# A change to a kernel

A Trainium2 kernel in raw Bass. Each change is traced through the code before it is run; then its result is given, and at the end why.

## The inputs

From the reference program:

~~~python
D_MODEL = 1024
BATCH = 1
SEQ = 512
DEPTH = 1
CHUNK = 64
BAND_PREV = 8
BAND = (BAND_PREV + 1) * CHUNK
REL_CLIP = 256
N_REL = REL_CLIP + CHUNK
W_A = D_MODEL // 2
HEAD_A = 64
H_A = W_A // HEAD_A
W_B = D_MODEL // 2
HEAD_B = 64
H_B = W_B // HEAD_B
DECAY_LORA = 64
A_LORA = 64
GATE_LORA = 128
D_FF = 4 * D_MODEL
ATT_COLS = 3 * W_A
RWKV_COLS = 3 * W_B + DECAY_LORA + A_LORA + GATE_LORA
GATE_COLS = 2 * D_MODEL
IN_COLS = ATT_COLS + RWKV_COLS + GATE_COLS
RMS_EPS = 1e-6
GN_EPS = HEAD_B * 1e-5
NEG_INF = -1e30
DEPTH_2 = 2
N_EVEN = (DEPTH_2 + 1) // 2
N_ODD = DEPTH_2 // 2
MIX_WIDTH = D_MODEL
HALF = MIX_WIDTH // 2
ML_HEADS = 4
ML_HD = HALF // ML_HEADS
ML_CHUNK = 64
FOX_HEADS = 8
FOX_HD = HALF // FOX_HEADS
FOX_QBLOCK = 128
SSM_HEADDIM = 64
SSM_HEADS = HALF // SSM_HEADDIM
SSM_GROUPS = 2
SSM_HPG = SSM_HEADS // SSM_GROUPS
SSM_STATE = 128
SSM_CONV = 4
SSM_CHUNK = 128
SSM_CONV_CH = HALF + 2 * SSM_GROUPS * SSM_STATE
POOL_WINDOWS = (2, 4, 8, 16)
FFN_CONV = 3
def setup_inputs(seed=0):
    out = dict(first_inputs(seed))
    for name, value in second_inputs(seed + 1).items():
        if name != "x":
            out[name + "_2"] = value
    return out
def setup_inputs(seed=0):
    import zlib
    import numpy as np
    out = dict(_drawn_inputs(seed))
    spreads = {}
    factors = {'ev_ml_norm_2': 8.0,
     'od_conv_b_2': 8.0,
     'od_d_skip_2': 8.0,
     'od_ssm_norm_2': 8.0,
     'od_pool_b_2': 8.0,
     'od_pool_scale_2': 2.824,
     'ffn_conv_b_2': 6.562}
    for name, (base, spread) in spreads.items():
        noise = np.random.default_rng([zlib.crc32(name.encode()), seed]).standard_normal(out[name].shape)
        drawn = base * np.exp(spread * noise) if base else spread * noise
        out[name] = __import__('jax').numpy.asarray(drawn.astype(out[name].dtype))
    for name, factor in factors.items():
        out[name] = (out[name] * factor).astype(out[name].dtype)
    return out
~~~

## The kernel

This version passes the check below. Parts that the changes do not touch are left out, as marked.

~~~python
from contextlib import ExitStack
import numpy as np
import concourse.bass as bass
from concourse import mybir
F32 = mybir.dt.float32
F32R = mybir.dt.float32r
BF16 = mybir.dt.bfloat16
I32 = mybir.dt.int32
ALU = mybir.AluOpType
ACT = mybir.ActivationFunctionType
AX_X = mybir.AxisListType.X
P = 128
T = 512
NT = T // P
D = 1024
KD = D // P
HALF = D // 2
KH = HALF // P
HEADS = 8
HD = 64
ML_HEADS = 4
# ... lines 22 to 24 left out
FF1 = 4096 // P
FF2 = 2816 // P
NEG = -1e30
RMS_EPS = 1e-6
LN_EPS = 1e-5
GN_EPS = HD * 1e-5
# ... lines 31 to 46 left out
AT_FIRST, APART = 3, 2
UNIT = 8
RING = 3
SPLIT = 3
# ... lines 51 to 67 left out
    at, out = 0, {}
# ... lines 69 to 74 left out
        self.sem, self.base = sem, 0
    def at(self, n):
        return self.base + n
    def close(self, n):
        self.base += n
class Chain:
    def __init__(self, sem):
        self.sem, self.n = sem, 0
    def mark(self, ins):
        self.n += 1
        ins.then_inc(self.sem, 1)
        return self.n
    def link(self, eng, ins):
        eng.wait_ge(self.sem, self.mark(ins))
class Weights:
# ... lines 90 to 100 left out
    def free(self, ins, signal=None, n=0):
# ... lines 102 to 117 left out
    def round_high(self, act, scalar, upto=None):
        while self.highs < (self.ahead() if upto is None else min(self.ahead(), upto)):
            u = self.highs
            act.wait_ge(self.landed[u % RING], 16 * (u // RING + 1))
            if u >= SPLIT:
                act.wait_ge(*self.release[u - SPLIT])
            scalar.activation(self.split[:, u % SPLIT, 0, :], self.raw[:, u % RING, :],
                              ACT.Copy).then_inc(self.high_done, 1)
            self.highs += 1
# ... lines 127 to 134 left out
class Before:
    def __init__(self, pe, act, dve, pool, high, ready, counts, order=tuple(range(KD))):
        self.order = order
        self.pe, self.act, self.dve, self.pool, self.counts = pe, act, dve, pool, counts
        self.high, self.ready = high, ready
    def count(self, signal):
        return sum(n for sig, n in self.counts if sig is signal)
    def close(self):
        for signal, n in self.counts:
            signal.close(n)
def network(nc, x_t, vectors, constants, rel_rev, stream, bias_line, bias_rows, gate_rows, out_t):
    n_units = stream.shape[0]
    ctx = ExitStack()
    with ctx:
# ... lines 149 to 155 left out
        xs = sb("x_split", [P, 2, KD, T], F32R)
# ... lines 157 to 164 left out
        hidden1 = split_over("hidden1_split", 0, FF1 // 2)
# ... lines 166 to 176 left out
        col = sb("col", [P, 128])
# ... lines 178 to 181 left out
        ps = ctx.enter_context(nc.psum_tensor("ps", [P, 8, T], F32))
        def v(name, i=0, n=1, rows=P):
            a = vec_cols[name][0] + i
            return vec[0:rows, a:a + n]
# ... lines 186 to 188 left out
        ident = c("ident")
        eps_of = {RMS_EPS: c("eps", 0, 1), LN_EPS: c("eps", 1, 1), GN_EPS: c("eps", 2, 1)}
        one = ones[:, 0:1]
        dve_chain = Chain(sem("dve_chain"))
        act_chain = Chain(sem("act_chain"))
        pool_chain = Chain(sem("pool_chain"))
# ... lines 195 to 198 left out
        wts = Weights(raw_units, split_units, [sem(f"unit_landed_{i}") for i in range(RING)], sem("unit_high"),
                      sem("unit_low"), sem("unit_used"), stream, n_units)
        tile_ready = Signal(sem("tile_ready"))
        tile_read = Signal(sem("tile_read"))
        read_act = Signal(sem("tile_read_act"))
        act_out = Signal(sem("act_out"))
        act_out2 = Signal(sem("act_out2"))
        dve_out = Signal(sem("dve_out"))
        dve_out2 = Signal(sem("dve_out2"))
        dve_out3 = Signal(sem("dve_out3"))
        high_out = Signal(sem("high_out"))
        low_out = Signal(sem("low_out"))
# ... lines 211 to 218 left out
        norm_pe = Signal(sem("norm_pe"))
        norm_act = Signal(sem("norm_act"))
        norm_dve = Signal(sem("norm_dve"))
        norm_pool = Signal(sem("norm_pool"))
        norm_high = Signal(sem("norm_high"))
        norm_low = Signal(sem("norm_low"))
        norm_low2 = Signal(sem("norm_low2"))
        side_pe, side_act, side_dve = Signal(sem("side_pe")), Signal(sem("side_act")), Signal(sem("side_dve"))
        V, S, TE, G = nc.vector, nc.scalar, nc.tensor, nc.gpsimd
        def bank(b, a=0, n=T, rows=slice(0, P)):
            return ps[rows, b, a:a + n]
        def tok(k, c0, n=P):
            return slice(c0 * P, c0 * P + n)
        def half(hh):
            return slice(HD * (hh % 2), HD * (hh % 2) + HD)
        def split_product(pe, out, n_k, rhs, signal, n, ready=None, shift=None):
            for k in range(n_k):
                if ready is not None:
                    ready(pe, k)
                high, low = wts.take(pe)
                last = k == n_k - 1
                TE.matmul(out, high, rhs(0, k), start=(k == 0), stop=False)
                TE.matmul(out, high, rhs(1, k), start=False, stop=False)
                ins = TE.matmul(out, low, rhs(0, k), start=False, stop=last and shift is None)
                wts.free(ins, signal if last else None, n)
            if shift is not None:
                ins = shift(pe, out)
            ins.then_inc(signal.sem, 1)
        def first_products(pe, rhs, before):
# ... lines 248 to 250 left out
            def high_part(m, i):
# ... lines 252 to 254 left out
                high, low = weights(m, k)
                TE.matmul(bank(m), high, rhs(0, k), start=(i == 0), stop=False)
                TE.matmul(bank(m), low, rhs(0, k), start=False, stop=False)
            def low_part(m, i):
                k = before.order[i]
                high, _ = weights(m, k)
                return TE.matmul(bank(m), high, rhs(1, k), start=False, stop=(i == UNIT - 1))
            for i in range(UNIT - APART):
                before.high(pe, before.order[i])
                for m in range(AT_FIRST):
                    high_part(m, i)
                before.ready(pe, before.order[i])
                for m in range(AT_FIRST):
                    low_part(m, i)
            for m in range(AT_FIRST):
                for i in range(UNIT - APART, UNIT):
                    if m == 0:
                        before.high(pe, before.order[i])
                    high_part(m, i)
                    if m == 0:
                        before.ready(pe, before.order[i])
                    ins = low_part(m, i)
# ... lines 277 to 283 stand in the diff
                if beside is not None:
                    beside(pe, 1)
            for m in range(0 if before is None else AT_FIRST, n_tiles):
                if m >= 4:
# ... lines 288 to 294 stand in the diff
            u0 = wts.lows
            @block.sync
            def _(sp):
                wts.load(sp)
            @block.gpsimd
            def _(pool):
                if before is not None:
                    wts.subtract_low(pool, G, u0 + 1)
                    before.pool(pool)
                wts.subtract_low(pool, G)
            if act:
                @block.scalar
                def _(a):
                    wts.round_high(a, S)
        def of(t):
            return lambda half, k: t[:, half, k, :]
        def nothing(engine):
            pass
        def xt(t):
            return x[:, t, :]
        def wt(a):
# ... lines 316 to 322 stand in the diff
                    ins = TE.matmul(bank(b, a + i, 1), tile[:, tok(0, i)], one, start=(j == 0),
                                    stop=(j == len(tiles) - 1))
            ins.then_inc(norm_pe.sem, 1)
        def spread_columns(pe, b, at):
            for i in range(NT):
                ins = TE.matmul(bank(b, i * P, P), col[:, at + i:at + i + 1].to_broadcast([P, P]), ident,
                                start=True, stop=True)
            ins.then_inc(norm_pe.sem, 1)
        def factor_pe(pe, squares, dve_n=1):
            column_sums(pe, SUMS, 4, squares)
            pe.wait_ge(norm_dve.sem, norm_dve.at(dve_n))
            spread_columns(pe, FACTOR, 8)
        def factor_act(act, n_pe, eps, mean_of=D):
            act.wait_ge(norm_pe.sem, norm_pe.at(n_pe))
            S.activation(col[:, 8:12], bank(SUMS, 4, 4), ACT.Sqrt, scale=1.0 / mean_of,
                         bias=eps_of[eps]).then_inc(norm_act.sem, 1)
        def factor_dve(dve, n_act):
            dve.wait_ge(norm_act.sem, norm_act.at(n_act))
            V.reciprocal(col[:, 8:12], col[:, 8:12]).then_inc(norm_dve.sem, 1)
        def root_after_linear(act, eps, n_dve):
            act.wait_ge(norm_dve.sem, norm_dve.at(n_dve))
            S.activation(col[:, 8:12], col[:, 4:8], ACT.Sqrt, bias=eps_of[eps]).then_inc(norm_act.sem, 1)
        def squares_after_linear(pe):
            pe.wait_ge(norm_dve.sem, norm_dve.at(0))
            column_sums(pe, SUMS, 4, (w[:, SQ_SUM, :],))
            pe.wait_ge(norm_act.sem, norm_act.at(0))
            column_sums(pe, FACTOR, 4, (w[:, LAST_SQ, :],))
            pe.wait_ge(norm_dve.sem, norm_dve.at(2))
            spread_columns(pe, FACTOR, 8)
        def mean_square_dve(dve):
            square = col[:, 4:8]
            dve.wait_ge(norm_pe.sem, norm_pe.at(1))
            dve_chain.link(dve, V.tensor_scalar(square, bank(SUMS, 4, 4), 1.0 / D, None, ALU.mult))
            dve.wait_ge(norm_pe.sem, norm_pe.at(2))
# ... lines 357 to 359 left out
        def in_pairs(dve, first, second):
            marks = []
            for t in range(KD + 1):
                if t < KD:
                    marks.append(dve_chain.mark(first(t)))
                if t >= 1:
                    dve.wait_ge(dve_chain.sem, marks[t - 1])
                    second(t - 1)
        def subtract_low(eng, src, t, sig):
            eng.tensor_tensor(xs[:, 1, t, :], src, xs[:, 0, t, :].bitcast(F32), ALU.subtract).then_inc(sig.sem, 1)
        def scale_dve(dve, gain, tmp, n_pe):
            def low(t):
                dve.wait_ge(norm_high.sem, norm_high.at(t + 1))
                subtract_low(V, w[:, tmp + t, :], t, norm_low)
            dve.wait_ge(norm_pe.sem, norm_pe.at(n_pe))
            for t in range(KD):
                V.scalar_tensor_tensor(w[:, tmp + t, :], xt(t), v(gain, t), bank(FACTOR), ALU.mult,
                                       ALU.mult).then_inc(norm_dve.sem, 1)
                if t % 2 == 0 and t:
                    low(t - 1)
            low(KD - 1)
        def scale_act(act, tmp, n_dve):
            for t in range(KD):
                act.wait_ge(norm_dve.sem, norm_dve.at(n_dve + t + 1))
                S.activation(xs[:, 0, t, :], w[:, tmp + t, :], ACT.Copy).then_inc(norm_high.sem, 1)
        def scale_pool(pool, tmp):
            for t in range(0, KD, 2):
                pool.wait_ge(norm_high.sem, norm_high.at(t + 1))
                subtract_low(G, w[:, tmp + t, :], t, norm_low2)
        def high_scaled(pe, t):
            pe.wait_ge(norm_high.sem, norm_high.at(t + 1))
        def ready_scaled(pe, t):
            if t:
                pe.wait_ge(norm_low.sem, norm_low.at((t + 1) // 2))
            pe.wait_ge(norm_low2.sem, norm_low2.at(t // 2 + 1))
        def first_norm():
            SQS, SUM, TMP = 30, 38, 40
            def pe(p):
                p.wait_ge(con_landed, 16)
                p.wait_ge(norm_act.sem, norm_act.at(KD))
                p.wait_ge(norm_dve.sem, norm_dve.at(1))
                factor_pe(p, (w[:, SUM, :], w[:, SQS + KD - 1, :]), dve_n=2)
            def act(a):
                for t in range(KD):
                    if t % 2 == 0:
                        a.wait_ge(x_landed[t // 2], 16)
                    S.activation(w[:, SQS + t, :], xt(t), ACT.Square).then_inc(norm_act.sem, 1)
                a.wait_ge(con_landed, 16)
                factor_act(a, 1, RMS_EPS)
                wts.round_high(a, S, 2)
                scale_act(a, TMP, 2)
            def dve(d):
                for t in range(1, KD - 1):
                    d.wait_ge(norm_act.sem, norm_act.at(t + 1))
                    ins = V.tensor_tensor(w[:, SUM, :], w[:, SQS if t == 1 else SUM, :], w[:, SQS + t, :], ALU.add)
                    if t < KD - 2:
                        dve_chain.link(d, ins)
                ins.then_inc(norm_dve.sem, 1)
                factor_dve(d, KD + 1)
                d.wait_ge(vec_landed, 16)
                scale_dve(d, "pre_mix_g", TMP, 2)
            return Before(pe=pe, act=act, dve=dve, pool=lambda p: scale_pool(p, TMP), high=high_scaled,
                          ready=ready_scaled,
                          counts=((norm_pe, 2), (norm_act, KD + 1), (norm_dve, 2 + KD), (norm_high, KD),
                                  (norm_low, KD // 2), (norm_low2, KD // 2)))
        def add_normed(y0, gain):
            def scaled(t):
                return V.scalar_tensor_tensor(w[:, y0 + t, :], w[:, y0 + t, :], v(gain, t), bank(FACTOR), ALU.mult,
                                              ALU.mult)
            def added(t):
# ... lines 430 to 466 stand in the diff
                root_after_linear(a, RMS_EPS, 1)
                for t in range(KD):
                    a.wait_ge(norm_dve.sem, norm_dve.at(t + 3))
                    S.activation(xs[:, 0, t, :], xt(t), ACT.Copy).then_inc(norm_high.sem, 1)
            def dve(d):
                mean_square_dve(d)
                d.wait_ge(norm_pe.sem, norm_pe.at(3))
                in_pairs(d, scaled, added)
            def pool(p):
                for t in range(KD):
                    p.wait_ge(norm_high.sem, norm_high.at(t + 1))
                    subtract_low(G, xt(t), t, norm_low2)
            return Before(pe=squares_after_linear, act=act, dve=dve, pool=pool, high=high_scaled,
                          ready=lambda p, t: p.wait_ge(norm_low2.sem, norm_low2.at(t + 1)),
                          counts=((norm_pe, 3), (norm_act, 1), (norm_dve, KD + 2), (norm_high, KD), (norm_low2, KD)))
        def layer_norm(name, layer, split=True):
            def pe(p):
                p.wait_ge(norm_dve.sem, norm_dve.at(-1))
                column_sums(p, SUMS, 4, (w[:, SQ_SUM, :],))
                p.wait_ge(norm_dve.sem, norm_dve.at(0))
                column_sums(p, MEAN, 4, (w[:, X_SUM, :],))
# ... lines 488 to 494 stand in the diff
                root_after_linear(a, LN_EPS, 2)
                for t in range(KD):
                    b = v(name + "_b", KD * layer + t)
                    a.wait_ge(norm_dve.sem, norm_dve.at(t + 4))
                    if split:
                        S.activation(xs[:, 0, t, :], xt(t), ACT.Identity, bias=b).then_inc(norm_high.sem, 1)
                    S.activation(xt(t), xt(t), ACT.Identity, bias=b).then_inc(norm_act.sem, 1)
            def dve(d):
                mean, var = col[:, 0:4], col[:, 4:8]
# ... lines 504 to 510 stand in the diff
                V.tensor_scalar(var, var, 0.0, None, ALU.max).then_inc(norm_dve.sem, 1)
                factor_dve(d, 1)
# ... lines 513 to 519 stand in the diff
                    V.scalar_tensor_tensor(xt(t), xt(t), v(name + "_g", KD * layer + t), bank(FACTOR), ALU.mult,
                                           ALU.mult).then_inc(norm_dve.sem, 1)
                in_pairs(d, centred, scaled)
            def pool(p):
                for t in range(KD):
                    p.wait_ge(norm_act.sem, norm_act.at(t + 2))
                    p.wait_ge(norm_high.sem, norm_high.at(t + 1))
                    subtract_low(G, xt(t), t, norm_low2)
            counts = ((norm_pe, 5), (norm_act, 1 + KD), (norm_dve, 3 + KD))
            return Before(pe=pe, act=act, dve=dve, pool=pool, high=high_scaled,
                          ready=lambda p, t: p.wait_ge(norm_low2.sem, norm_low2.at(t + 1)),
                          counts=counts + ((norm_high, KD), (norm_low2, KD)) if split else counts)
        def ssm_norm():
            SQS = 28
            dst = odd_split
            def pe(p):
                p.wait_ge(norm_act.sem, norm_act.at(4))
                factor_pe(p, [w[:, SQS + t, :] for t in range(4)])
            def act(a):
                def high(t):
                    S.activation(dst[:, 0, t, :], w[:, YS + t, :], ACT.Copy).then_inc(norm_high.sem, 1)
                for t in range(4):
                    a.wait_ge(dve_out2.sem, dve_out2.at(t + 1))
                    S.activation(w[:, SQS + t, :], w[:, YS + t, :], ACT.Square).then_inc(norm_act.sem, 1)
                high(4)
                high(5)
# ... lines 546 to 551 left out
            def dve(d):
                def low(t, n):
                    d.wait_ge(norm_high.sem, norm_high.at(n))
                    V.tensor_tensor(dst[:, 1, t, :], w[:, YS + t, :], dst[:, 0, t, :].bitcast(F32),
                                    ALU.subtract).then_inc(norm_low.sem, 1)
# ... lines 557 to 559 left out
                d.wait_ge(norm_pe.sem, norm_pe.at(2))
# ... lines 561 to 569 left out
            def high_ready(p, t):
                p.wait_ge(norm_high.sem, norm_high.at(place(t)))
            def ready(p, t):
                p.wait_ge(norm_low.sem, norm_low.at(place(t)))
            return Before(pe=pe, act=act, dve=dve, pool=nothing, high=high_ready, ready=ready,
                          order=(4, 5, 6, 7, 0, 1, 2, 3),
                          counts=((norm_pe, 2), (norm_act, 5), (norm_dve, 5), (norm_high, KD), (norm_low, KD),
                                  (dve_out2, 4)))
        def to_token_major(jobs, read, scaled=None):
            n_banks = 4 * len(jobs)
            @block.tensor
            def _(pe):
                pe.wait_ge(read.sem, read.at(0))
# ... lines 583 to 638 left out
        def stage_qkv():
# ... lines 640 to 663 left out
            def _(act):
                before.act(act)
                for m in range(12):
                    wts.round_high(act, S, m + SPLIT)
                    act.wait_ge(tile_ready.sem, tile_ready.at(m + 1))
                    S.activation(w[:, Q1 + m, :], bank(m % 4), ACT.Copy,
                                 scale=HD ** -0.5 if m < 4 else 1.0).then_inc(read_act.sem, 1)
# ... lines 671 to 696 left out
        def stage_band():
# ... lines 698 to 702 left out
            sums, negs = col[:, 64:96], col[:, 96:128]
            u0 = wts.block // UNIT
# ... lines 705 to 720 left out
            def _(pe):
# ... lines 722 to 762 left out
                def dense(first, last):
                    for b, k in steps[first:last]:
# ... lines 765 to 773 left out
                        high, low = wts.take(pe)
# ... lines 775 to 840 left out
            def _(act):
# ... lines 842 to 848 left out
                def copy(p):
# ... lines 850 to 891 left out
        def stage_rwkv_in():
            raw = w[:, EE:EE + 3, :].rearrange("p a t -> p (a t)")
            pads = [raw[:, 0:T + 1], raw[:, T + 8:2 * T + 9]]
            u0 = wts.block // UNIT
# ... lines 896 to 1382 left out
        def stage_merge():
            GA, MG = 24, 28
            SQS = 38
# ... lines 1386 to 1412 left out
            def norm_spread(pe):
                pe.wait_ge(norm_dve.sem, norm_dve.at(5))
                for t in range(4):
                    for i in range(NT):
                        for h in range(2):
                            at = 8 * t + 2 * i + h
                            ins = TE.matmul(bank(4 + t, i * P, P, half(h)), norms[:, at:at + 1].to_broadcast([P, HD]),
                                            ident, start=True, stop=True)
# ... lines 1421 to 1424 left out
            u0 = wts.block // UNIT
# ... lines 1426 to 1454 left out
            def _(act):
# ... lines 1456 to 1465 left out
                S.activation(norms, bank(4, 0, 32), ACT.Sqrt, scale=1.0 / HD,
                             bias=eps_of[GN_EPS]).then_inc(norm_act.sem, 1)
# ... lines 1468 to 1471 left out
                for kind, m in merge_order():
                    if kind == "gate":
                        for j in range(2):
                            slot = 2 * (m % 2) + j
                            if (m, j) in EARLY_GATES:
                                act.wait_ge(gate_landed[slot], 16 * loads_of[m, j])
                                S.activation(w[:, GA + slot, :], w[:, GA + slot, :], ACT.Sigmoid,
                                             bias=v("gate_bias", 8 * j + m)).then_inc(read_act.sem, 1)
# ... lines 1480 to 1547 left out
        def stage_linear(n_k, src, mode, out=None, sums=None, before=None, prior=tile_read, scaled=False,
                         ready=split_ready):
            centre = sums == "both"
            out = xt if mode == "residual" else out
            block0, u0 = wts.block, wts.highs
# ... lines 1553 to 1557 left out
            def _(pe):
                def first_mean(p):
                    p.wait_ge(tile_read.sem, tile_read.at(1))
                    TE.matmul(bank(FACTOR), w[:, NEG_MEAN, 0:P], xt(0), start=True,
                              stop=True).then_inc(norm_pe.sem, 1)
# ... lines 1563 to 1565 left out
                def shift(p, out):
                    p.wait_ge(side_act.sem, side_act.at(1))
                    return TE.matmul(out, mean_weights[:, :], first_high[:, 0, :], start=False, stop=True)
                for m in range(0 if before is None else AT_FIRST, KD):
                    if m == (2 if before is None else AT_FIRST) and centre:
                        if scaled:
                            TE.matmul(bank(FACTOR), mean_weights[:, :], first_high[:, 0, :], start=True,
                                      stop=True).then_inc(norm_pe.sem, 1)
# ... lines 1574 to 1577 left out
                    else:
                        pe.wait_ge(prior.sem, prior.at(m - 3))
# ... lines 1580 to 1583 left out
            def _(act):
# ... lines 1585 to 1587 left out
                for m in range(KD):
                    wts.round_high(act, S, (block0 + (m + 1) * n_k) // UNIT + SPLIT)
                    if m == 0 and scaled:
                        act.wait_ge(dve_out2.sem, dve_out2.at(1))
                        act.wait_ge(tile_read.sem, tile_read.at(1))
                        S.activation(first_high[:, 0, :], xt(0), ACT.Copy).then_inc(side_act.sem, 1)
                    for t in () if sums is None or m == 0 else (0, 1) if m == 1 else (m,):
# ... lines 1595 to 1600 left out
                        S.activation(w[:, SQ + t % 2, :], out(t), ACT.Square).then_inc(norm_act.sem, 1)
            @block.vector
            def _(dve):
                def add_square(k):
                    dve.wait_ge(norm_act.sem, norm_act.at(act0 + k + 1))
                    a = w[:, SQ if k == 1 else SQ_SUM, :]
                    V.tensor_tensor(w[:, SQ_SUM, :], a, w[:, SQ + k % 2, :], ALU.add).then_inc(norm_dve.sem, 1)
# ... lines 1608 to 1614 left out
                for m in range(KD):
# ... lines 1616 to 1625 left out
                    else:
                        ins = V.tensor_tensor(out(m), out(m), bank(m % 4), ALU.add)
                    ins.then_inc(tile_read.sem, 1)
                    if centre and m == 0:
                        dve.wait_ge(norm_pe.sem, norm_pe.at(pe0 + 1))
                        V.tensor_tensor(xt(0), xt(0), bank(FACTOR), ALU.add).then_inc(norm_dve.sem, 1)
                    if centre and m >= 1:
# ... lines 1633 to 1635 left out
                        ins = V.tensor_tensor(w[:, X_SUM, :], xt(0) if m == 1 else w[:, X_SUM, :], xt(m), ALU.add)
                        if m < KD - 1:
                            dve_chain.link(dve, ins)
                        else:
                            ins.then_inc(norm_dve.sem, 1)
            if before is None and ready is split_ready:
                low_out.close(n_k)
            tile_ready.close(KD)
            tile_read.close(KD)
            if sums is not None:
                norm_act.close(KD)
                norm_dve.close(KD - 2 + 2 * shift)
            if centre:
                norm_pe.close(1)
            if scaled:
                side_act.close(1)
# ... lines 1652 to 1697 stand in the diff
        HM, HF2 = 0, 16
        EVEN_SCALE = {0: float(P) ** -0.5, 4: HD ** -0.5}
        def even_tile(m, b):
            return V.tensor_scalar(w[:, m, :], bank(b), v("ev_b", m), EVEN_SCALE.get(m // 4, 1.0), ALU.add, ALU.mult)
        def stage_even_in():
            u0 = wts.block // UNIT
            n_jobs = len(EVEN_FIRST)
            before = post_ffn()
            GATES = 36
            rows = ((0, 4, "ev_bi"), (4, 4, "ev_bf"), (8, 8, "ev_bff"))
            def row(i, n=8):
                return w[0:n, ROWS + i, :]
            def gates_pe(pe, m):
                if m == 1:
                    for k in range(KD):
                        ins = TE.matmul(ps[0:16, 4, :], v("ev_gates", 16 * k, 16), xt(k), start=(k == 0),
                                        stop=(k == KD - 1))
                    ins.then_inc(side_pe.sem, 1)
                elif m == 3:
                    pe.wait_ge(side_dve.sem, side_dve.at(1))
                    for j, (first, n, _) in enumerate(rows):
                        ins = TE.matmul(ps[0:n, 4 + j, :], c("ident", first, n, rows=16), w[0:16, GATES, :],
                                        start=True, stop=True)
                    ins.then_inc(side_pe.sem, 1)
                elif m == 10:
                    pe.wait_ge(side_dve.sem, side_dve.at(4))
# ... lines 1724 to 1726 left out
                    ins.then_inc(side_pe.sem, 1)
            def gates_act(act, m):
                if m == 5:
                    for j, n in ((1, 4), (2, 8)):
                        tmp = row(j + 3, n)
                        act.wait_ge(side_dve.sem, side_dve.at(j + 1))
                        act_chain.link(act, S.activation(tmp, tmp, ACT.Exp, scale=-1.0))
                        S.activation(tmp, tmp, ACT.Ln, bias=ones[0:n, 0:1]).then_inc(side_act.sem, 1)
            def gates_dve(dve, m):
                if m == 2:
                    dve.wait_ge(side_pe.sem, side_pe.at(1))
                    V.tensor_copy(w[0:16, GATES, :], ps[0:16, 4, :]).then_inc(side_dve.sem, 1)
                elif m == 4:
                    dve.wait_ge(side_pe.sem, side_pe.at(2))
                    for j, (_, n, b) in enumerate(rows):
                        dve_chain.link(dve, V.tensor_scalar(row(j, n), ps[0:n, 4 + j, :], v(b, rows=n), None, ALU.add))
                    for j, n in ((1, 4), (2, 8)):
                        dve_chain.link(dve, V.tensor_scalar(row(j + 3, n), row(j, n), -1.0, None, ALU.mult))
                        V.tensor_tensor(row(j + 3, n), row(j, n), row(j + 3, n), ALU.max).then_inc(side_dve.sem, 1)
                elif m in (5, 6):
                    j, n = m - 4, (4, 8)[m - 5]
                    z, tmp, out = row(j, n), row(j + 3, n), row(j + 5, n)
                    dve.wait_ge(side_act.sem, side_act.at(j))
# ... lines 1750 to 1752 left out
                if m == 6:
                    V.tensor_tensor(row(0, 4), row(0, 4), row(1, 4), ALU.subtract).then_inc(side_dve.sem, 1)
                    dve_chain.link(dve, V.tensor_scalar(row(3), row(2), -1.0, None, ALU.mult))
                    dve_chain.link(dve, V.memset(w[:, ML_PARTS:ML_PARTS + 2, :], 0.0))
                    dve.wait_ge(side_dve.sem, side_dve.at(4))
# ... lines 1758 to 1761 left out
                elif m == 14:
                    dve.wait_ge(side_pe.sem, side_pe.at(3))
# ... lines 1764 to 1808 left out
        def stage_even_mix():
# ... lines 1810 to 1816 left out
            sums, negs, lows = (col[:, a:a + 32] for a in (64, 96, 48))
            u0 = wts.block // UNIT
# ... lines 1819 to 1853 left out
            def _(pe):
# ... lines 1855 to 1934 left out
                def dense(first, last):
                    for b, k in steps[first:last]:
# ... lines 1937 to 1944 left out
                        n_k = KD if kind == "tile" else KH
                        high, low = wts.take(pe)
# ... lines 1947 to 1987 left out
            def _(dve):
# ... lines 1989 to 2019 left out
                def centre(i):
                    s = ml_cols(sums, i)
                    out, vals = by_head(divided[i % 2]), by_head(value_bank(i))
                    mean, var = col[:, 4:4 + ML_HEADS], col[:, 8:8 + ML_HEADS]
# ... lines 2024 to 2103 left out
            def _(act):
                def pair_exps(p):
                    if p >= 2:
                        act.wait_ge(pe_out.sem, pe_out.at(2 * p - 2))
                    for hh in range(2):
                        at = 2 * p + hh
                        act.wait_ge(dve_out.sem, dve_out.at(at + 1))
                        S.activation(forget_e[p % 2][hh][:, 0:width(p)], bank(SCORE + hh, 0, width(p)), ACT.Exp,
                                     bias=negs[:, at:at + 1], accum_out=sums[:, at:at + 1]).then_inc(act_out.sem, 1)
# ... lines 2113 to 2119 left out
                def exps(n):
# ... lines 2121 to 2123 left out
                    S.activation(e[n % 2][:, 0:width(n)], bank(SCORE + n % 2, 0, width(n)), ACT.Exp,
                                 bias=negs[:, n:n + 1]).then_inc(act_out.sem, 1)
                def copy(n):
# ... lines 2127 to 2133 left out
                def root(i):
                    act.wait_ge(var_out.sem, var_out.at(i + 1))
                    S.activation(col[:, 12:12 + ML_HEADS], col[:, 8:8 + ML_HEADS], ACT.Sqrt, scale=1.0 / P,
                                 bias=eps_of[LN_EPS]).then_inc(side_act.sem, 1)
# ... lines 2138 to 2212 left out
        def stage_conv_ffn_up(layer):
            y0 = 2 * FF2
            u0 = wts.block // UNIT
# ... lines 2216 to 2224 left out
            def _(act):
# ... lines 2226 to 2233 left out
                for m in range(2 * FF2):
# ... lines 2235 to 2238 left out
                    S.activation(w[:, y0 + m % 4, :], bank(m % 4), ACT.Identity, scale=taps(m)[2],
                                 bias=v("ffn_b", layer * 44 + (m % 2) * FF2 + m // 2)).then_inc(act_out.sem, 1)
# ... lines 2241 to 2277 left out
        def stage_odd_in():
            y0 = 46
            u0 = wts.block // UNIT
# ... lines 2281 to 2351 left out
            def _(act):
                wts.round_high(act, S, u0 + SPLIT)
                before.act(act)
                for n, m in enumerate(ODD_ORDER):
# ... lines 2356 to 2360 left out
                    if m >= 4:
                        act.wait_ge(tile_ready.sem, tile_ready.at(n + 1))
                        S.activation(w[:, m, :], bank(n % 4), ACT.Identity, scale=v("conv_w", 24 + m - 4),
                                     bias=v("conv_b", m - 4)).then_inc(act_out.sem, 1)
# ... lines 2365 to 2403 left out
        def stage_ssd():
# ... lines 2405 to 2409 left out
            def _(pe):
                def decay(n):
# ... lines 2412 to 2419 left out
                    if n >= 2:
                        pe.wait_ge(act_out.sem, act_out.at(n - 1))
# ... lines 2422 to 2440 left out
            def _(act):
                for n, (g, j, hh) in enumerate(items):
# ... lines 2443 to 2446 left out
                    S.activation(e[n % 2][:, 0:wd], bank(2 + n % 2, 0, wd), ACT.Exp).then_inc(act_out.sem, 1)
            @block.vector
            def _(dve):
                for n, (g, j, hh) in enumerate(items):
                    wd = T - j * P
                    dve.wait_ge(act_out.sem, act_out.at(n + 1))
# ... lines 2453 to 2466 left out
        def stage_last():
# ... lines 2468 to 2476 left out
                last.dve(dve)
            @block.sync
            def _(sp):
                for t in range(KD):
                    sp.wait_ge(norm_act.sem, norm_act.at(t + 2))
                    sp.dma_start(out_t[t * P:(t + 1) * P], x[:, t, :]).then_inc(dma_out.sem, 16)
                sp.wait_ge(dma_out.sem, dma_out.at(16 * KD))
            last.close()
            dma_out.close(16 * KD)
        steps = [
            ("inputs", stage_inputs),
            ("qkv", stage_qkv),
            ("band", stage_band),
            ("rwkv_in", stage_rwkv_in),
            ("rwkv_chunks", stage_rwkv_chunks),
# ... lines 2492 to 2500 stand in the diff
                                              ready=lambda pe, k: pe.wait_ge(norm_low.sem, norm_low.at(0)))),
            ("ffn_up_0", lambda: stage_conv_ffn_up(0)),
            ("ffn_down_0", lambda: stage_linear(FF2, of(hidden2), "residual", sums="both")),
            ("odd_in", stage_odd_in),
            ("x_tok", lambda: to_token_major([(XS, XTK)], tile_read, scaled=lambda i: col[:, 16 + 8 * i:24 + 8 * i])),
            ("ssd", stage_ssd),
            ("odd_out", lambda: stage_linear(KD, of(odd_split), "residual", sums="both",
                                             before=ssm_norm())),
            ("ffn_up_1", lambda: stage_conv_ffn_up(1)),
            ("ffn_down_1", lambda: stage_linear(FF2, of(hidden2), "residual", sums="both")),
            ("last", stage_last),
        ]
        with nc.Block() as block:
            for _, run in steps:
# ... lines 2515 to 2547 left out
        at, k = cols[name]
# ... lines 2549 to 2587 left out
        at, k = cols[name]
# ... lines 2589 to 2626 left out
~~~

## The check

Each version is built for the chip and then run in the instruction-level simulator with its race detector on. The run must end, and the outputs must be finite and agree with the reference within bounds. A version can fail by a data race, a semaphore race, a deadlock, NaN or inf, wrong values, a read of memory that it has not written, or a refusal by the build. The simulator fills memory that was never written with NaN and refuses most reads of bytes that still belong to an earlier tile. The race detector takes semaphore waits and drains, with what follows from them, as order. Queue order serves between TensorE's matmuls and transposes, except in the row-tile case below; on another engine it does not order a compute instruction's write after an earlier compute instruction's read, whatever the distance. It also counts as data races, when nothing orders them, two engines on one PSUM bank and 32-partition quadrant, reads included; two matmuls from different row tiles of one tiling mode into one bank and quadrant; and two Pool instructions in which different Q7 cores both read or both write the same 16 partitions, the cores being counted from each operand's start partition. A wait on an engine's compute instruction covers its earlier compute instructions. Most reads of SBUF or PSUM bytes last written under another tensor's name are refused, padding included.

## Change 1, to the kernel above

~~~diff
--- before.py
+++ after.py
@@ -277,7 +277,7 @@
                 wts.block += UNIT
                 wts.free(ins, tile_ready, m + 1)
                 ins.then_inc(tile_ready.sem, 1)
-        def product(pe, n_tiles, n_k, rhs, read, before=None, beside=None, prior=None):
+        def product(pe, n_tiles, n_k, rhs, read, before=None, beside=None, prior=None, late=None):
             if before is not None:
                 before.pe(pe)
                 first_products(pe, rhs, before)
@@ -288,7 +288,7 @@
                     pe.wait_ge(read.sem, read.at(m - 3))
                 elif prior is not None:
                     pe.wait_ge(prior.sem, prior.at(m - 3))
-                split_product(pe, bank(m % 4), n_k, rhs, tile_ready, m + 1)
+                split_product(pe, bank(m % 4), n_k, rhs, tile_ready, m + 1, late if m == AT_FIRST else None)
                 if beside is not None:
                     beside(pe, m)
         def weight_programs(block, act=True, before=None):
@@ -316,7 +316,7 @@
             return lambda t: w[:, a + t, :]
         SQ_SUM, X_SUM, SQ, NEG_MEAN = 46, 47, 48, 45
         LAST_SQ = SQ + (KD - 1) % 2
-        FACTOR, MEAN, SUMS = 7, 6, 5
+        FACTOR, MEAN, SUMS, SPREAD_MEAN = 7, 6, 5, 4
         def column_sums(pe, b, a, tiles):
             for i in range(NT):
                 for j, tile in enumerate(tiles):
@@ -430,37 +430,32 @@
                 V.tensor_tensor(xt(t), xt(t), w[:, y0 + t, :], ALU.add).then_inc(norm_dve.sem, 1)
             return scaled, added
         def post_mix_pre_ffn():
-            SQS, SUM, TMP = 8, 16, 20
             scaled, added = add_normed(0, "post_mix_g")
-            def pe(p):
-                squares_after_linear(p)
-                p.wait_ge(norm_act.sem, norm_act.at(1 + KD))
-                p.wait_ge(norm_pool.sem, norm_pool.at(1))
-                factor_pe(p, (w[:, SUM, :], w[:, SQS + KD - 2, :], w[:, SQS + KD - 1, :]), dve_n=KD + 3)
             def act(a):
                 root_after_linear(a, RMS_EPS, 1)
                 for t in range(KD):
                     a.wait_ge(norm_dve.sem, norm_dve.at(t + 3))
-                    S.activation(w[:, SQS + t, :], xt(t), ACT.Square).then_inc(norm_act.sem, 1)
-                factor_act(a, 4, RMS_EPS)
-                scale_act(a, TMP, KD + 3)
+                    S.activation(xs[:, 0, t, :], xt(t), ACT.Identity, scale=v("pre_ffn_g", t)).then_inc(norm_high.sem, 1)
+                    S.activation(w[:, FFN_SQUARES + t, :], xt(t), ACT.Square).then_inc(norm_act.sem, 1)
             def dve(d):
                 mean_square_dve(d)
                 d.wait_ge(norm_pe.sem, norm_pe.at(3))
-                in_pairs(d, scaled, added)
-                factor_dve(d, KD + 2)
-                scale_dve(d, "pre_ffn_g", TMP, 5)
-            def pool(p):
-                for t in range(1, KD - 2):
-                    p.wait_ge(norm_act.sem, norm_act.at(t + 2))
-                    ins = G.tensor_tensor(w[:, SUM, :], w[:, SQS if t == 1 else SUM, :], w[:, SQS + t, :], ALU.add)
-                    if t < KD - 3:
-                        pool_chain.link(p, ins)
-                ins.then_inc(norm_pool.sem, 1)
-                scale_pool(p, TMP)
-            return Before(pe=pe, act=act, dve=dve, pool=pool, high=high_scaled, ready=ready_scaled,
-                          counts=((norm_pe, 5), (norm_act, KD + 2), (norm_dve, 2 * KD + 3), (norm_pool, 1),
-                                  (norm_high, KD), (norm_low, KD // 2), (norm_low2, KD // 2)))
+                marks = []
+                for t in range(KD + 2):
+                    if t < KD:
+                        marks.append(dve_chain.mark(scaled(t)))
+                    if 1 <= t <= KD:
+                        d.wait_ge(dve_chain.sem, marks[t - 1])
+                        added(t - 1)
+                    if t >= 2:
+                        d.wait_ge(norm_high.sem, norm_high.at(t - 1))
+                        V.scalar_tensor_tensor(xs[:, 1, t - 2, :], xt(t - 2), v("pre_ffn_g", t - 2),
+                                               xs[:, 0, t - 2, :].bitcast(F32), ALU.mult, ALU.subtract
+                                               ).then_inc(norm_low.sem, 1)
+            return Before(pe=squares_after_linear, act=act, dve=dve, pool=nothing, high=high_scaled,
+                          ready=lambda p, t: p.wait_ge(norm_low.sem, norm_low.at(t + 1)),
+                          counts=((norm_pe, 3), (norm_act, KD + 1), (norm_dve, KD + 2), (norm_high, KD),
+                                  (norm_low, KD)))
         def post_ffn():
             scaled, added = add_normed(36, "post_ffn_g")
             def act(a):
@@ -488,7 +483,7 @@
                 p.wait_ge(norm_act.sem, norm_act.at(0))
                 column_sums(p, FACTOR, 4, (w[:, LAST_SQ, :],))
                 p.wait_ge(norm_dve.sem, norm_dve.at(1))
-                spread_columns(p, MEAN, 0)
+                spread_columns(p, SPREAD_MEAN, 0)
                 p.wait_ge(norm_dve.sem, norm_dve.at(3))
                 spread_columns(p, FACTOR, 8)
             def act(a):
@@ -504,7 +499,7 @@
                 d.wait_ge(norm_pe.sem, norm_pe.at(2))
                 V.tensor_scalar(mean, bank(MEAN, 4, 4), -1.0 / D, None, ALU.mult).then_inc(norm_dve.sem, 1)
                 d.wait_ge(norm_dve.sem, norm_dve.at(1))
-                dve_chain.link(d, V.tensor_tensor(var, mean, mean, ALU.mult))
+                dve_chain.link(d, V.scalar_tensor_tensor(var, bank(MEAN, 4, 4), -1.0 / D, mean, ALU.mult, ALU.mult))
                 dve_chain.link(d, V.scalar_tensor_tensor(var, bank(SUMS, 4, 4), 1.0 / D, var, ALU.mult, ALU.subtract))
                 d.wait_ge(norm_pe.sem, norm_pe.at(3))
                 dve_chain.link(d, V.scalar_tensor_tensor(var, bank(FACTOR, 4, 4), 1.0 / D, var, ALU.mult, ALU.add))
@@ -513,7 +508,7 @@
                 def centred(t):
                     if t == 0:
                         d.wait_ge(norm_pe.sem, norm_pe.at(4))
-                    return V.tensor_tensor(xt(t), xt(t), bank(MEAN), ALU.add)
+                    return V.tensor_tensor(xt(t), xt(t), bank(SPREAD_MEAN), ALU.add)
                 def scaled(t):
                     if t == 0:
                         d.wait_ge(norm_pe.sem, norm_pe.at(5))
@@ -1652,46 +1647,81 @@
                 dve_out2.close(1)
             if before is not None:
                 before.close()
+        FFN_SQUARES, FFN_FACTOR = 8, 44
         def stage_relu2_up(before=None, prior=None):
             n_tiles = FF1 // 2
             RL, SQ = 32, 34
             u0 = wts.block // UNIT
+            factor = w[:, FFN_FACTOR, :]
+            LATE = KD - 2
+            def factor_sums(pe, k):
+                if k == LATE:
+                    pe.wait_ge(side_dve.sem, side_dve.at(1))
+                    for i in range(NT):
+                        ins = TE.matmul(bank(SUMS, i, 1), w[:, FFN_SQUARES, tok(0, i)], one, start=True, stop=True)
+                    ins.then_inc(side_pe.sem, 1)
             @block.tensor
             def _(pe):
-                product(pe, n_tiles, KD, of(xs), read_act, before, prior=prior)
+                def factor_spread(p, m):
+                    if m == AT_FIRST:
+                        p.wait_ge(side_dve.sem, side_dve.at(2))
+                        for i in range(NT):
+                            ins = TE.matmul(bank(MEAN, i * P, P), col[:, 8 + i:9 + i].to_broadcast([P, P]), ident,
+                                            start=True, stop=True)
+                        ins.then_inc(side_pe.sem, 1)
+                if before is None:
+                    product(pe, n_tiles, KD, of(xs), tile_read, prior=prior)
+                else:
+                    product(pe, n_tiles, KD, of(xs), tile_read, before, factor_spread, late=factor_sums)
             weight_programs(block, act=False, before=before)
             @block.scalar
             def _(act):
-                def high(m):
-                    act.wait_ge(dve_out.sem, dve_out.at(m + 1))
-                    S.activation(hidden1[:, 0, m, :], w[:, SQ + m % 2, :], ACT.Copy).then_inc(high_out.sem, 1)
                 if before is not None:
                     wts.round_high(act, S, u0 + SPLIT)
                     before.act(act)
+                    wts.round_high(act, S, u0 + 1 + SPLIT)
+                    act.wait_ge(side_pe.sem, side_pe.at(1))
+                    S.activation(col[:, 8:12], bank(SUMS, 0, 4), ACT.Sqrt, scale=1.0 / D,
+                                 bias=eps_of[RMS_EPS]).then_inc(side_act.sem, 1)
                 for m in range(n_tiles):
                     wts.round_high(act, S, u0 + m + SPLIT)
-                    act.wait_ge(tile_ready.sem, tile_ready.at(m + 1))
+                    act.wait_ge(tile_read.sem, tile_read.at(m + 1))
                     if m >= 2:
-                        act.wait_ge(dve_out.sem, dve_out.at(m - 1))
-                    S.activation(w[:, RL + m % 2, :], bank(m % 4), ACT.Relu).then_inc(read_act.sem, 1)
-                    high(m)
+                        act.wait_ge(low_out.sem, low_out.at(m - 1))
+                    S.activation(w[:, SQ + m % 2, :], w[:, RL + m % 2, :], ACT.Square).then_inc(act_out.sem, 1)
+                    act.wait_ge(act_out.sem, act_out.at(m + 1))
+                    S.activation(hidden1[:, 0, m, :], w[:, SQ + m % 2, :], ACT.Copy).then_inc(high_out.sem, 1)
             @block.vector
             def _(dve):
                 if before is not None:
                     before.dve(dve)
+                    for t in range(1, KD):
+                        dve.wait_ge(norm_act.sem, norm_act.at(t + 2))
+                        ins = V.tensor_tensor(w[:, FFN_SQUARES, :], w[:, FFN_SQUARES, :], w[:, FFN_SQUARES + t, :],
+                                              ALU.add)
+                        if t < KD - 1:
+                            dve_chain.link(dve, ins)
+                    ins.then_inc(side_dve.sem, 1)
+                    dve.wait_ge(side_act.sem, side_act.at(1))
+                    V.reciprocal(col[:, 8:12], col[:, 8:12]).then_inc(side_dve.sem, 1)
+                    dve.wait_ge(side_pe.sem, side_pe.at(2))
+                    dve_chain.link(dve, V.tensor_copy(factor, bank(MEAN)))
                 for m in range(n_tiles):
                     r, q = w[:, RL + m % 2, :], w[:, SQ + m % 2, :]
-                    dve.wait_ge(read_act.sem, read_act.at(m + 1))
-                    V.tensor_tensor(q, r, r, ALU.mult).then_inc(dve_out.sem, 1)
+                    dve.wait_ge(tile_ready.sem, tile_ready.at(m + 1))
+                    V.scalar_tensor_tensor(r, bank(m % 4), 0.0, factor, ALU.max, ALU.mult).then_inc(tile_read.sem, 1)
                     dve.wait_ge(high_out.sem, high_out.at(m + 1))
                     V.tensor_tensor(hidden1[:, 1, m, :], q, hidden1[:, 0, m, :].bitcast(F32),
                                     ALU.subtract).then_inc(low_out.sem, 1)
                     dve.wait_ge(low_out.sem, low_out.at(m + 1))
             tile_ready.close(n_tiles)
-            read_act.close(n_tiles)
-            dve_out.close(n_tiles)
+            tile_read.close(n_tiles)
+            act_out.close(n_tiles)
             high_out.close(n_tiles)
             if before is not None:
+                side_pe.close(2)
+                side_act.close(1)
+                side_dve.close(2)
                 before.close()
         ROWS = 28
         ML_PARTS, FORGET_PARTS = ROWS + 4, ROWS + 5
@@ -2492,9 +2522,9 @@
             ("merge", stage_merge),
             ("w_out", lambda: stage_linear(KD, of(merged_split), "copy", wt(0), sums="squares", prior=read_act)),
             ("up_a", lambda: stage_relu2_up(post_mix_pre_ffn())),
-            ("down_a", lambda: stage_linear(FF1 // 2, of(hidden1), "copy", wt(36), prior=read_act)),
+            ("down_a", lambda: stage_linear(FF1 // 2, of(hidden1), "copy", wt(36))),
             ("up_b", lambda: stage_relu2_up(prior=tile_read)),
-            ("down_b", lambda: stage_linear(FF1 // 2, of(hidden1), "add", wt(36), sums="squares", prior=read_act)),
+            ("down_b", lambda: stage_linear(FF1 // 2, of(hidden1), "add", wt(36), sums="squares")),
             ("even_in", stage_even_in),
             ("even_mix", stage_even_mix),
             ("even_out", lambda: stage_linear(KH, mlstm_half, "residual", sums="both", scaled=True,
~~~

### Trace

**Step 1. Inventory.**
- `product` gains `late`, passed to `split_product` as `ready` for tile 3.
- `SPREAD_MEAN = 4` is a new bank name.
- `post_mix_pre_ffn`: ACT writes `xs[:,0,t]` as gain·x and the squares in w 8..15. DVE writes `xs[:,1,t]`. The pool work and factor multiply are gone, and counts change.
- `layer_norm`: the mean spread moves from bank 6 to bank 4, and `var` reads `bank(MEAN,4,4)`.
- `stage_relu2_up`: the factor is made beside tile 3 (banks 5 and 6, `col` 8:12, w 44, side_*). DVE now evacuates and ACT squares. Signals become tile_read and act_out.
- `down_a` and `down_b` drop `prior=read_act`.

**Step 2. Is the algebra kept?**
The token factor is 1/sqrt(mean+eps), positive, and constant over the contraction. The old value is relu(W·(g·x·f)). The new one is `ALU.max` with 0.0, then `ALU.mult` by `factor`, equal to it. The low part is x·g − high, with high = rounded g·x. Squaring follows the factor. The values agree up to rounding.

**Step 3. Norm counts.**
norm_pe: two `column_sums` and one `spread_columns` give 3. norm_act: root 1 plus 8 squares gives 9 = KD+1. norm_dve: `post_ffn` runs the same `mean_square_dve` and `added` with KD+2, so the added tile t is count t+3, which ACT awaits. norm_high is 8 and norm_low is 8. All match `counts`.

**Step 4. The ten-trip DVE loop.**
- t=0: scaled(0).
- t=1: scaled(1), wait for mark 0, added(0) gives norm_dve 3.
- t=2: scaled(2), added(1), wait norm_high 1, low(0). ACT sends norm_high 1 after norm_dve 3, already issued.
- t=5: low(3) needs norm_high 4, which needs norm_dve 6, from added(3) at t=4.
- t=9: low(7) needs norm_high 8, from added(7) at t=8.

No cycle. Is `xt(t-2)` read before DVE's own write has landed? The VectorE page warns that a same-engine read after write needs a semaphore. Here norm_high follows ACT's wait on that write, so the order is carried.

**Step 5. Early writes to xs.**
xs is now written right after the first `added`. Could PE still be reading it, or whatever w_out reads? DVE waits `norm_pe.at(3)` first, and those matmuls sit behind all of w_out on PE. Matmuls complete in program order according to the Trainium skill's TensorE page, so the readers are finished. The same chain covers squares in w 8..15 and low parts in `xs[:,1]`.

**Step 6. First tiles and weight units.**
`first_products` uses banks 0..2 and units 0..2, with ready at norm_low t+1, one per tile. ACT rounds units 0..2, runs `before.act`, then `round_high(u0 + 1 + SPLIT)` rounds unit 3, waiting for unit 0's release by tile_ready 1. PE reaches that once DVE has finished low(7), whose inputs ACT has already sent. Tile 3 then has its high part, and Pool, with no norm work, makes the low part.

Main loop: unit 4 is rounded at ACT m=2, before its own tile wait, and after DVE has read tiles 0 and 1. Tile 4 also needs tile_read 1. Unit 15 is rounded at m=13, needing only tile_read up to 13, while PE is at tile 15. No cycle.

**Step 7. Factor handshake.**
DVE sums squares for t=1..7. It waits norm_act t+2, the count of square t, and links the in-place sum in w 8 between trips. The last trip gives side_dve 1. PE in tile 3 at k=6 waits for it before `wts.take`, writes bank 5 columns 0..3, and gives side_pe 1. ACT takes the root, giving side_act 1. DVE takes the reciprocal, giving side_dve 2. PE after tile 3 (`beside(pe, 3)`) spreads into bank 6, giving side_pe 2. DVE copies to w 44 with a link. `beside(pe, 1)` matches no branch. Closes 2, 1, 2 equal the increments.

Could the four `start=True` matmuls disturb the open bank 3 group? `first_mm` clears only its own bank, so bank 3 keeps its bits. ACT reads bank 5 while PE is in bank 3, and DVE reads bank 6 while PE is at tile 4 in bank 0 (held by tile_read 1).

`col` 8:12 was read by the norm spread on PE. ACT's rewrite follows side_pe 1, later on PE. The rewrite is ordered.

**Step 8. Tile 3's bank.**
`product` has no prior for m=3 in up_a. Bank 3's last reader was w_out's DVE evacuation of m=7. `squares_after_linear` waits `norm_act.at(0)`, which ACT sends with square 7, itself made from that output. Ordered.

**Step 9. Main loop hazards.**
- r slots: DVE writes w 32 at m=0 and again at m=2. Between them DVE waited high_out 1, after ACT's Square of it.
- q slots: ACT's m=2 write waits low_out 1, DVE's read of q 0. That DVE instruction followed high_out 1, so ACT's own Copy read is covered too.
- ACT's Copy waits act_out m+1. DVE's low waits high_out m+1, which covers the q write.
- PE tile 4 waits tile_read 1; tile 15 waits 12.
- hidden1 may lie over w 0..31 (`split_over` is left out). ACT's first write there follows tile_read 1, which follows the factor copy, the square sums and PE's read of w 8. Safe in either layout.

low_out is not closed here. The following `stage_linear` closes n_k=16, as printed. ACT's new waits use the same open base.

**Step 10. Operands.**
The evacuation has one PSUM input (the bank) and factor in SBUF. The `var` operation likewise has one PSUM input. Identity with a `[P,1]` scale is within ACTIVATE's form, and Identity with a vector scale already occurs. PE reads fp32 from w and `one`. All are legal by the pages.

**Step 11. up_b and the down stages.**
up_b reads w 44 and unnormalised xs. down_a writes w 36..43, and no sums are requested, so 45..49 stay out; the printed lines never touch 44. up_b's priors tile_read.at(-3..0) come from down_a's last four reads, KD=8. down_a's default prior at(-3..0) names up_a reads 13..16, in banks 0..3. This is right because the bank's reader is now DVE, signalling tile_read. up_b's hidden1 writes follow tile_ready after down_a's matmuls.

**Step 12. layer_norm.**
`var` gets (−sum/D)·mean with mean = −sum/D, giving mean². The bank 6 read runs while PE may spread after norm_dve 1, and that spread is now in bank 4, so no collision. Does bank 4 have leftover readers? Before the spread PE waits norm_dve 1 and norm_act 0, which cover earlier DVE and ACT work. Later bank 4 writes come after `first_products`, whose waits follow every scaled tile and hence every `centred` read. `last` has no following product.

**Step 13. Weighing.**
No fault was found. The riskiest new access is the PE read of w 8 with its bank 5 write inside tile 3, closed by `pe.wait_ge(side_dve.sem, side_dve.at(1))` and ACT's wait on side_pe 1. The left-out `split_over`, `ahead` and `release` bodies leave some doubt. The forecast is that the version will pass.

Verdict before the run: it passes the check (chance of passing: 86 in 100).

### Result

The version passed the check. It also gave the right result on a Trainium2 chip.

## Why change 1 passed

A near version failed with a data race:

~~~text
PsumBankConflict: PSUM bank conflict (core 0): PE WRITE(ps) and the earlier DVE READ(ps) both use PSUM bank 6, partitions 0-31, and nothing orders them: the earlier instruction is DVE instruction #1007 and engine PE is only synchronized with DVE instructions through #1006.
[cut]
~~~

From that version to this one:

~~~diff
--- before.py
+++ after.py
@@ -317,5 +317,5 @@
         SQ_SUM, X_SUM, SQ, NEG_MEAN = 46, 47, 48, 45
         LAST_SQ = SQ + (KD - 1) % 2
-        FACTOR, MEAN, SUMS = 7, 6, 5
+        FACTOR, MEAN, SUMS, SPREAD_MEAN = 7, 6, 5, 4
         def column_sums(pe, b, a, tiles):
             for i in range(NT):
@@ -484,5 +484,5 @@
                 column_sums(p, FACTOR, 4, (w[:, LAST_SQ, :],))
                 p.wait_ge(norm_dve.sem, norm_dve.at(1))
-                spread_columns(p, MEAN, 0)
+                spread_columns(p, SPREAD_MEAN, 0)
                 p.wait_ge(norm_dve.sem, norm_dve.at(3))
                 spread_columns(p, FACTOR, 8)
@@ -509,5 +509,5 @@
                     if t == 0:
                         d.wait_ge(norm_pe.sem, norm_pe.at(4))
-                    return V.tensor_tensor(xt(t), xt(t), bank(MEAN), ALU.add)
+                    return V.tensor_tensor(xt(t), xt(t), bank(SPREAD_MEAN), ALU.add)
                 def scaled(t):
                     if t == 0:
~~~

In `layer_norm`, DVE raises `norm_dve` to 1 with the `mean` instruction. Change 1 makes the next DVE instruction, `V.scalar_tensor_tensor(var, bank(MEAN, 4, 4), ...)`, read bank 6 again. PE waits only `p.wait_ge(norm_dve.sem, norm_dve.at(1))` before it spreads the mean, so nothing orders that second read before the spread.

The near version still spread into `MEAN`, bank 6. Its message names a PE write and the earlier DVE read #1007 in bank 6, with PE synchronised only through #1006. The message does not quote source lines; likely #1006 is the `mean` instruction and #1007 the `var` one. The three differing hunks fit this.

Here `SPREAD_MEAN = 4` sends the spread to bank 4 and `centred` reads it there, after `norm_pe.at(4)`. The sums in bank 6 stay untouched while `var` reads them. The old `var` line read only `mean` in SBUF, which protected the passing kernel.

The deciding rule stands in the check and in the message: two engines on one PSUM bank and quadrant need an order, reads included. The Trainium skill's PSUM page says the same of the chip, where the collision raises an error. The near version on a chip: not run.

The trace in hindsight. The forecast was right. Step 12 decided it: the bank 6 read runs "while PE may spread after norm_dve 1, and that spread is now in bank 4". That is the near version's fault, closed by the right line, though step 13 ranked the read of w 8 as riskier. Left-out lines carried part of step 12 (`last` and the later bank 4 writes) and the bodies of `split_over`, `ahead` and `release` behind steps 6 and 9. The pass settles these for the simulator, and the stated chip run gave the right result.

To carry over. When a change makes an instruction read a PSUM bank again after the semaphore increment that lets another engine write that bank, check that a later wait covers the new read or that the write goes to another bank.
